# A change to a kernel

A Trainium2 kernel in Tile for eight cores. Each change is traced through the code before it is run; then its result is given, and at the end why.

## The inputs

From the reference program:

~~~python
D_MODEL = 1024
BATCH = 1
SEQ = 256
DEPTH = 4
MEM_LEN = 256
N_MIXERS = 3
MIX_W = 3 * D_MODEL // 4
XATTN_HEADS = 4
XATTN_W = D_MODEL - MIX_W
XATTN_HD = XATTN_W // XATTN_HEADS
DA_HD = 64
DA_HEADS = MIX_W // (2 * DA_HD)
Q_BLOCK = 128
N_BUCKETS = 32
MAX_DISTANCE = 128
HG_DK = 128
HG_HEADS = MIX_W // HG_DK
HG_DV = MIX_W // HG_HEADS
HG_CHUNK = 64
CONV_W = 3
D_FF = ((8 * D_MODEL // 3 + 255) // 256) * 256
LN_EPS = 1e-5
ALPHA = (2 * DEPTH) ** 0.25
BETA = (8 * DEPTH) ** -0.25
N_ATTN = (DEPTH + 2) // 3
N_HGRN = (DEPTH + 1) // 3
N_CONV = DEPTH // 3
ATTN_IN = 3 * MIX_W + XATTN_W
HGRN_IN = 5 * MIX_W + XATTN_W
CONV_IN = 3 * MIX_W + XATTN_W
kernel_name = 'hybrid_diffattn_hgrn2_shortconv_encoder'
_drawn_inputs = setup_float32
def setup_float32(seed: int = 0) -> dict:
    key = jax.random.key(0)
    ks = jax.random.split(key, 18)
    def nrm(k, shape, scale):
        return jax.random.normal(k, shape, jnp.float32) * scale
    return {
        'x': nrm(ks[0], (BATCH, SEQ, D_MODEL), 1.0),
        'mem': nrm(ks[1], (BATCH, MEM_LEN, D_MODEL), 1.0),
        'rel_bias': nrm(ks[2], (N_BUCKETS, DA_HEADS), 0.5),
        'attn_w_in': nrm(ks[3], (N_ATTN, D_MODEL, ATTN_IN), D_MODEL ** -0.5),
        'attn_lambda': nrm(ks[4], (N_ATTN, 4, DA_HD), 0.1),
        'attn_subln': 1.0 + nrm(ks[5], (N_ATTN, 2 * DA_HD), 0.02),
        'hgrn_w_in': nrm(ks[6], (N_HGRN, D_MODEL, HGRN_IN), D_MODEL ** -0.5),
        'hgrn_lower_bound': 1.0 + nrm(ks[7], (DEPTH, 2, MIX_W), 0.1),
        'hgrn_norm': 1.0 + nrm(ks[8], (N_HGRN, MIX_W), 0.02),
        'conv_w_in': nrm(ks[9], (N_CONV, D_MODEL, CONV_IN), D_MODEL ** -0.5),
        'conv_w': nrm(ks[10], (N_CONV, CONV_W, MIX_W), CONV_W ** -0.5),
        'mem_w_kv': nrm(ks[11], (DEPTH, D_MODEL, 2 * XATTN_W), D_MODEL ** -0.5),
        'w_o': nrm(ks[12], (DEPTH, D_MODEL, D_MODEL), BETA * D_MODEL ** -0.5),
        'ln_gain': 1.0 + nrm(ks[13], (DEPTH, 2, D_MODEL), 0.02),
        'ln_bias': nrm(ks[14], (DEPTH, 2, D_MODEL), 0.02),
        'ffn_w_up': nrm(ks[15], (DEPTH, D_MODEL, 2 * D_FF), D_MODEL ** -0.5),
        'ffn_conv': nrm(ks[16], (DEPTH, CONV_W, 2 * D_FF), CONV_W ** -0.5),
        'ffn_w_down': nrm(ks[17], (DEPTH, D_FF, D_MODEL), BETA * D_FF ** -0.5),
    }
def setup_float32(seed=0):
    import zlib
    import numpy as np
    out = dict(_drawn_inputs(seed))
    spreads = {}
    factors = {'attn_subln': 8.0, 'hgrn_lower_bound': 8.0, 'hgrn_norm': 25.421}
    for name, (base, spread) in spreads.items():
        noise = np.random.default_rng([zlib.crc32(name.encode()), seed]).standard_normal(out[name].shape)
        drawn = base * np.exp(spread * noise) if base else spread * noise
        out[name] = __import__('jax').numpy.asarray(drawn.astype(out[name].dtype))
    for name, factor in factors.items():
        out[name] = (out[name] * factor).astype(out[name].dtype)
    return out
def setup_inputs():
    return {k: jnp.asarray(v).astype(jnp.bfloat16) for k, v in setup_float32(0).items()}
~~~

## The kernel

This version passes the check below. Parts that the changes do not touch are left out, as marked.

~~~python
import math
import numpy as np
import ml_dtypes
import concourse.bass as bass
from concourse import mybir
BF = mybir.dt.bfloat16
F32 = mybir.dt.float32
A = mybir.AluOpType
AF = mybir.ActivationFunctionType
X = mybir.AxisListType.X
ALL = ("core_a", "core_b", "hbm")
GROUPS = [list(range(8))]
ALPHA = 8.0 ** 0.25
EPS = 1e-5
KINDS = [0, 1, 2, 0]
LB = ml_dtypes.bfloat16
LNEXP = "natural_log_exp_and_others"
def input_shard_spec():
    return {
        "mem_w_kv": (None, None, ALL),
        "w_o": (None, None, ALL),
        "ffn_w_down": (None, None, ALL),
    }
def _onehot_rel():
    rel = np.arange(511) - 255
    n = np.abs(rel)
    nf = np.maximum(n, 1).astype(np.float32)
    large = 8 + (np.log(nf / np.float32(8)) / np.float32(math.log(16.0)) * np.float32(8)).astype(np.int32)
    large = np.minimum(large, 15)
    b = np.where(rel > 0, 16, 0) + np.where(n < 8, n, large)
    oh = np.zeros((32, 512), np.float32)
    oh[b, np.arange(511)] = 1.0
    return oh
# ... lines 34 to 79 left out
def _pick():
    a = np.zeros((32, 2, 128), np.float32)
    a[0::2, 0] = 1
    a[1::2, 1] = 1
    return a
def _core_table():
    c = np.zeros((8, 128, 4, 96), np.float32)
    for r in range(8):
        for half in range(2):
            for d in range(64):
                c[r, half * 64 + d, r // 2, d] = 1
            for e in range(32):
                c[r, half * 64 + (r % 2) * 32 + e, r // 2, 64 + e] = 1
    return c.reshape(8, 128, 384)
def kernel(tc, ins, outs):
    nc = tc.nc
    ve, se, te, gp, sy = nc.vector, nc.scalar, nc.tensor, nc.gpsimd, nc.sync
# ... lines 97 to 101 left out
    ET = mybir.EngineType
    with ExitStack() as st:
        pool = st.enter_context(tc.sbuf_pool(name="sb", bufs=1))
        pp = st.enter_context(tc.psum_pool(name="ps", bufs=1))
        dp = st.enter_context(tc.tile_pool(name="dr", bufs=1, space=bass.MemoryType.DRAM))
        st.enter_context(tc.manual_schedule(engines={ET.PE, ET.DVE, ET.Activation}))
        cnt = [0]
        def T(shape, dt=BF, tag=None, bufs=None, name=None):
            cnt[0] += 1
            kw = {}
            if tag is not None:
                kw["tag"] = tag
                if bufs is not None:
                    kw["bufs"] = bufs
            return pool.tile(shape, dt, name=name or f"t{cnt[0]}", **kw)
        def PS(shape=(128, 512)):
            cnt[0] += 1
            return pp.tile(list(shape), F32, name=f"p{cnt[0]}", tag="b", bufs=7)
        def PT():
            cnt[0] += 1
            return pp.tile([128, 1024], BF, name=f"q{cnt[0]}", tag="b", bufs=7)
        junk = pp.tile([128, 512], F32, name="junk")
        def keep_warm(ns):
            for _ in range(int(ns / 187 + 0.5)):
                te.matmul(junk[:, 0:448], lhsT=cpk[:, 0:128], rhs=cpk[:], start=True, stop=True)
        def const(arr, name, dt=BF, eng=gp):
            t = nc.inline_tensor(arr.astype(LB) if dt == BF else arr.astype(np.float32), name=name)
            s = T(list(arr.shape), dt, name="c_" + name)
            eng.dma_start(out=s[:], in_=t[:])
            return s
        def dep(ins_, after, cls):
            if after is not None:
                tc.add_manual_dep(ins_.ins, after.ins.name,
                                  mybir.DependencyInfo(cls, mybir.DependencyReason.DATA), reason="order")
            return ins_
        def load(out_, in_, after=None, eng=sy, **kw):
            return dep(eng.dma_start(out=out_, in_=in_, **kw), after, mybir.DependencyClass.Sync)
# ... lines 139 to 144 left out
        def load_kv(a):
            load(wkv[:, 2 * a:2 * a + 2], ins["mem_w_kv"][2 * a:2 * a + 2].rearrange("l (p k) c -> p l k c", k=8))
# ... lines 147 to 152 left out
        se.dma_start(out=relcol[:], in_=ins["rel_bias"][:, bass.ds(sep_hd, 1)], allow_slow_non_contiguous=True)
# ... lines 154 to 160 left out
        def load_win(l, after=None):
            kind = KINDS[l]
            src = ins[("attn_w_in", "hgrn_w_in", "conv_w_in")[kind]][l // 3]
            nb = 5 if kind == 1 else 3
            w = T([128, 8, nb * 128 + 64], tag="win", bufs=2)
            win[l] = w
            def blk(j, after=after):
                load(w[:, :, j * 128:(j + 1) * 128],
                     src[:, bass.ds(hd * 128 + j * 768, 128)].rearrange("(k p) c -> p k c", p=128), after)
            def xblk(after=after):
                load(w[:, :, nb * 128:],
                     src[:, bass.ds((pid // 2) * 64 + nb * 768, 64)].rearrange("(k p) c -> p k c", p=128), after)
            return blk, xblk, nb
        def load_win_all(l, after=None):
            blk, xblk, nb = load_win(l, after)
            for j in range(nb):
                blk(j)
            xblk()
        def load_wo(l, after=None):
            wo[l] = T([128, 6, 128], tag="wo", bufs=2)
            load(wo[l][:], ins["w_o"][l, 0:768, :].rearrange("(r p) c -> p r c", p=128), after)
            wox[l] = T([128, 2, 128], tag="wox", bufs=2)
            load(wox[l][:], ins["w_o"][l, 768:1024, :].rearrange("(p a) c -> p a c", a=2), after)
        def load_up(l, after=None):
            wup[l] = T([128, 8, 704], tag="wup", bufs=2)
            for j in range(2):
                load(wup[l][:, :, j * 352:(j + 1) * 352],
                     ins["ffn_w_up"][l, :, bass.ds(pid * 352 + j * 2816, 352)].rearrange("(k p) c -> p k c", p=128), after)
        def load_dn(l, after=None):
            wdn[l] = T([128, 8, 3, 128], tag="wdn", bufs=1)
            src = ins["ffn_w_down"][l].rearrange("(r q) c -> q r c", r=8)
            load(wdn[l][:, :, 0:2, :], src[0:256].rearrange("(p i) r c -> p r i c", i=2), after)
            load(wdn[l][0:96, :, 2, :], src[256:352], after)
# ... lines 194 to 206 left out
        def loads_small():
            gp.dma_start(out=lamrow[:], in_=ins["attn_lambda"].rearrange("n a d -> (n a d)").partition_broadcast(128))
            gp.dma_start(out=rows[25:27], in_=ins["attn_subln"])
            for a, b, t, c in ((0, 8, ins["ln_gain"].rearrange("l j c -> (l j) c"), gpid),
                               (8, 16, ins["ln_bias"].rearrange("l j c -> (l j) c"), gpid),
                               (16, 24, ins["hgrn_lower_bound"].rearrange("l j c -> (l j) c"), ghd),
                               (24, 25, ins["hgrn_norm"], ghd),
                               (27, 30, ins["conv_w"][0], ghd)):
                gp.dma_start(out=rows[a:b], in_=t[:, bass.ds(c * 128, 128)])
            gp.dma_start(out=pick[:], in_=pick_d[:])
        def loads_1(after):
            blk0[1](after)
            blk0[0](2, after)
        def loads_2(after):
            load_wo(0, after)
            load(lnrows[0:8], ins["ln_gain"].rearrange("l j c -> (l j) c"), after)
            load(lnrows[8:16], ins["ln_bias"].rearrange("l j c -> (l j) c"), after)
            for j in range(2):
                load(cvrows[j * 12:(j + 1) * 12],
                     ins["ffn_conv"].rearrange("l t c -> (l t) c")[:, bass.ds(pid * 352 + j * 2816, 352)], after)
            load_up(0, after)
            load_kv(1)
# ... lines 229 to 258 left out
            def __init__(self, *dsts):
                self.dsts = dsts
                self.n = 0
            def __enter__(self):
                self.cm = tc.collective(replica_groups=GROUPS, shared_outs=list(self.dsts), sems=len(self.dsts))
                self.cc = self.cm.__enter__()
                self.incs = []
                return self
            def send(self, src, i, pattern="R p f -> S p R f", **kw):
                self.incs.append((i, self.cc.remote_dma_broadcast_einops(self.dsts[i], src, remote_sem=self.cc.sems[i], repeat=pattern, **kw)))
            def __exit__(self, *a):
                if a[0] is None:
                    for i, inc in self.incs:
                        self.cc.wait_inc(self.cc.sems[i], inc, acquire=[self.dsts[i]])
                return self.cm.__exit__(*a)
        def prep_mm(w, C, l, j, spans=None):
            g0 = (2 * l + j) * 264
            out_ = []
            for c0, c1 in spans or (((0, C),) if C <= 512 else ((512, C), (0, 512))):
                p = PS()
                for k in range(8):
                    te.matmul(p[:, 0:c1 - c0], lhsT=gbflat[:, g0 + k * 33:g0 + k * 33 + 128], rhs=w[:, k, c0:c1], start=(k == 0), stop=(k == 7))
                out_.append((p, c0, c1))
            return C, out_
        def prep_cp(a, corr=None):
            C, parts = a
            if corr is None:
                corr = T([33, C], tag=f"corr{C}", bufs=2)
            for p, c0, c1 in parts:
                se.copy(corr[:, c0:c1], p[0:33, 0:c1 - c0])
            return corr
        def prep_weights(*a):
            return prep_cp(prep_mm(*a))
# ... lines 292 to 310 left out
                def partials():
                    q = PS()
                    te.matmul(q[0:4, 0:256], lhsT=oneb[:, 0], rhs=zs[:, 0], start=True, stop=False)
                    te.matmul(q[0:4, 0:256], lhsT=oneb[:, 1], rhs=zs[:, 1], start=False, stop=True)
                    ve.tensor_scalar(hi[:], q[0:4, 0:256], lomask[:], None, A.mult)
                    ve.tensor_tensor(part[:], q[0:4, 0:256], hi[:], A.subtract)
                    ga.send(part[:], 0 if z is None else 1, "R p f -> S (R p) f")
# ... lines 318 to 327 left out
        def stats_pick(tot):
            p = PS()
            for j in range(2):
                te.matmul(p[:, j * 256:(j + 1) * 256], lhsT=pick[:, j], rhs=tot[:], start=True, stop=True)
            return p
        def stats_rest(p, zown, msr_too=True):
# ... lines 334 to 345 left out
            zc = T([128, 256], F32, tag="mean", bufs=2)
            def center():
                ve.tensor_tensor(zc[:], zown[:], p[:, 0:256], A.subtract)
            return zc, rstd, center
        def rstd_cols(rstd):
            p = PS()
            for b in range(2):
                te.matmul(p[:, b:b + 1], lhsT=rstd[0:1, b * 128:(b + 1) * 128], rhs=one11[:], start=True, stop=True)
            rc = T([128, 2], F32, tag="rc", bufs=2)
            se.copy(rc[:], p[:, 0:2])
            return rc
        def residual(zc, rstd, idx):
            t = T([128, 256], F32, tag="rt", bufs=2)
            ve.tensor_tensor(t[:], zc[:], rstd[:], A.mult)
            r = T([128, 256], F32, tag="res", bufs=2)
            ve.tensor_scalar(r[:], t[:], ag_own[:, idx:idx + 1], ag_own[:, 8 + idx:9 + idx], A.mult, A.add)
            if idx == 8:
                return r, None
            rg = T([128, 256], F32, tag="resg", bufs=2)
            ve.tensor_scalar(rg[:], r[:], prm[:, idx + 1:idx + 2], None, A.mult)
            return r, rg
        def main_t(dst, w, c0, c1, z, first, last, hook=None, at=4):
            for k in range(8):
                if k == at and hook is not None:
                    hook()
                m = te.matmul(dst, lhsT=w[:, k, c0:c1], rhs=z[:, k], start=(first and k == 0), stop=(last and k == 7))
                if k == 0:
                    m0 = m
            return m0
        def corr_t(dst, c0, c1, corr, last=True):
            te.matmul(dst, lhsT=corr[:, c0:c1], rhs=msr[:], start=False, stop=last)
        def main_r(dst, w, c0, c1, z, b, first, last):
            for k in range(8):
                te.matmul(dst, lhsT=z[:, k, b * 128:(b + 1) * 128], rhs=w[:, k, c0:c1], start=(first and k == 0), stop=(last and k == 7))
        def corr_r(dst, c0, c1, corr, b, last=True):
            te.matmul(dst, lhsT=msr[:, b * 128:(b + 1) * 128], rhs=corr[:, c0:c1], start=False, stop=last)
        def scaled(dst, src, rstd, s=1.0):
            if rstd is None:
                ve.tensor_scalar(dst, src, s, None, A.mult)
            elif s == 1.0:
                ve.tensor_tensor(dst, src, rstd[0:dst.shape[0]], A.mult)
            else:
                ve.scalar_tensor_tensor(dst, src, s, rstd[0:dst.shape[0]], A.mult, A.mult)
        class XA:
            def __init__(self, l):
                self.l = l
            def q(self, xp, rstd):
                self.xq = T([64, 256], tag="xq", bufs=1)
                scaled(self.xq[:], xp[0:64, 0:256], rstd, 0.125)
            def s(self):
                self.sp = PS()
                for b in range(2):
                    te.matmul(self.sp[:, b * 256:(b + 1) * 256], lhsT=self.xq[:, b * 128:(b + 1) * 128], rhs=kx[:, self.l], start=True, stop=True)
            def mx(self):
                self.nm = T([128, 2], F32, tag="xnm", bufs=1)
                ve.reduce_max(self.nm[:], self.sp[:].rearrange("p (b m) -> p b m", b=2), axis=X, negate=True)
            def ex(self, *bs):
                if 0 in bs or not bs:
                    self.sm = T([128, 2], F32, tag="xsm", bufs=1)
                    self.pr = T([128, 2, 256], tag="xpr", bufs=1)
                for b in bs or range(2):
                    se.activation(self.pr[:, b], self.sp[:, b * 256:(b + 1) * 256], AF.Exp, bias=self.nm[:, b:b + 1], accum_out=self.sm[:, b:b + 1])
            def dg(self):
                rs = T([128, 2], F32, tag="xrs", bufs=1)
                ve.reciprocal(rs[:], self.sm[:])
                self.d = T([128, 2, 128], tag="xdg", bufs=1)
                for b in range(2):
                    ve.tensor_scalar(self.d[:, b], ident, rs[:, b:b + 1], None, A.mult)
            def wt(self, two=False):
                self.wp = [PS(), PS()] if two else [PS()] * 2
                self.two = two
                for k in range(2):
                    c = 0 if two else k * 256
                    for b in range(2):
                        te.matmul(self.wp[k][:, c + b * 128:c + (b + 1) * 128], lhsT=self.pr[:, b, k * 128:(k + 1) * 128],
                                  rhs=self.d[:, b], start=True, stop=True)
            def cp(self, eng=None):
                self.w = T([128, 2, 256], tag="xwt", bufs=1)
                wv = self.w[:].rearrange("p k t -> p (k t)")
                if eng is se:
                    se.copy(wv, self.wp[0][:])
                elif eng is ve:
                    ve.tensor_copy(wv, self.wp[0][:])
                else:
                    ve.tensor_copy(self.w[:, 0], self.wp[0][:, 0:256])
                    se.copy(self.w[:, 1], self.wp[1][:, 0:256] if self.two else self.wp[0][:, 256:512])
            def o(self):
                self.op = PS()
                for m in range(2):
                    te.matmul(self.op[0:32, 0:256], lhsT=vx[:, self.l, m, :], rhs=self.w[:, m], start=(m == 0), stop=(m == 1))
            def fin(self, ga, i):
                xo = T([32, 256], tag="xo", bufs=2)
                c = se.copy(xo[:], self.op[0:32, 0:256])
                ga.send(xo[:], i, "R (p a) f -> S (R p) a f", sizes={"a": 2, "p": 16})
                return c
        def rms_sq(oT):
            sq = T([128, 256], tag="osq", bufs=1)
            se.activation(sq[:], oT, AF.Square)
            return sq
        def rms_mm(sq):
            p = PS()
            te.matmul(p[:, 0:256], lhsT=ones_e[:], rhs=sq[:], start=True, stop=True)
            return p
        def rms_fin(p, e):
            ln = T([128, 256], F32, tag="oln", bufs=1)
            se.activation(ln[:], p[:, 0:256], AF.Ln, bias=eps1[:, e:e + 1])
            r = T([128, 256], F32, tag="orstd", bufs=1)
            se.activation(r[:], ln[:], AF.Exp, scale=-0.5)
            return r
        corr_us = [None] * 4
        win3 = [None]
# ... lines 457 to 474 left out
        def prep_u(l, *spans):
            return prep_mm(wup[l], 704, l, 0, spans)
        def prep_u2(l, a):
            corr_us[l] = prep_cp(a, corr_us[l])
        SMALL, LARGE = (512, 704), (0, 512)
        ss3 = []
        def bias_mm():
            ss = [PS(), PS()]
            for m in range(2):
                for b in range(2):
                    te.matmul(ss[m][:, b * 256:(b + 1) * 256], lhsT=anti, rhs=biasT[:, (1 - b) * 128:(3 - b) * 128], start=(b == 0), stop=False)
            return ss
        def da_phase(l, z, tot, zown, corr, xall, oall):
# ... lines 488 to 493 left out
            if has:
                sps = []
            m0 = main_t(qk[:, 256:512], w, 128, 256, z, True, not has, (lambda: sps.append(stats_pick(tot))) if has else None)
            if has:
                sp = sps[0]
            main_t(qk[:, 0:256], w, 0, 128, z, not has, not has)
            ss = ss3 if has else bias_mm()
            if has:
# ... lines 502 to 506 left out
            def v_main():
                for b in range(2):
                    main_r(vp[:, b * 128:(b + 1) * 128], w, 256, 384, z, b, b == 0 or not has, not has)
            if has:
                zc, rstd, center = stats_rest(sp, zown)
                def qk_corr():
                    corr_t(qk[:, 256:512], 128, 256, corr, False)
                    corr_t(qk[:, 0:256], 0, 128, corr)
                main_t(xp[0:64, 0:256], w, 384, 448, z, True, False, qk_corr, 6)
            qT = T([128, 256], tag="qT", bufs=1)
            kT = T([128, 256], tag="kT", bufs=1)
            scaled(kT[:], qk[:, 256:512], rstd)
            scaled(qT[:], qk[:, 0:256], rstd, 0.125)
            if has:
                corr_t(xp[0:64, 0:256], 384, 448, corr)
                xa.q(xp, rstd)
            else:
                prep_kx(0, True)
            for m in range(2):
                for b in range(2):
                    te.matmul(ss[m][:, b * 256:(b + 1) * 256], lhsT=qT[m * 64:(m + 1) * 64, b * 128:(b + 1) * 128],
                              rhs=kT[m * 64:(m + 1) * 64], start=False, stop=(b == 1))
            sms = T([128, 2, 2], F32, tag="sm", bufs=2)
            rs = T([128, 2, 2], F32, tag="rs", bufs=2)
            dgs = T([128, 2, 2, 128], tag="dgs", bufs=1)
            prs = [T([128, 2, 256], tag="pr", bufs=2) for _ in range(2)]
            nms = [T([128, 2], F32, tag="nm", bufs=2) for _ in range(2)]
            def mx(m):
                ve.reduce_max(nms[m][:], ss[m][:].rearrange("p (b m) -> p b m", b=2), axis=X, negate=True)
            def ex(m):
                for b in range(2):
                    se.activation(prs[m][:, b], ss[m][:, b * 256:(b + 1) * 256], AF.Exp, bias=nms[m][:, b:b + 1], accum_out=sms[:, m, b:b + 1])
            def dgm(m):
                ve.reciprocal(rs[:, m], sms[:, m])
                for b in range(2):
                    if m:
                        ve.tensor_scalar(dgs[:, m, b], ident, rs[:, m, b:b + 1], neglam[:, n:n + 1], A.mult, A.mult)
                    else:
                        ve.tensor_scalar(dgs[:, m, b], ident, rs[:, m, b:b + 1], None, A.mult)
            mx(0)
            mx(1)
            ex(0)
            ex(1)
            v = T([128, 2, 128], tag="v", bufs=1)
            if has:
                xa.s()
                rc = rstd_cols(rstd)
                xa.mx()
                v_main()
                for b in range(2):
# ... lines 557 to 560 left out
            else:
                main_t(xp[0:64, 0:256], w, 384, 448, z, True, True)
                xa.q(xp, None)
                xa.s()
# ... lines 565 to 570 left out
            else:
                xa.mx()
            wp = [PS(), PS()]
            if has:
                pu_ = prep_u(l, (0, 256))
            for k in range(2):
                for b in range(2):
                    for m in range(2):
                        te.matmul(wp[k][:, b * 128:(b + 1) * 128], lhsT=prs[m][:, b, k * 128:(k + 1) * 128],
                                  rhs=dgs[:, m, b], start=(m == 0), stop=(m == 1))
            wt = T([128, 2, 256], tag="wT", bufs=1)
            ve.tensor_copy(wt[:, 0], wp[0][:, 0:256])
# ... lines 583 to 608 left out
            xa.o()
            with Gather(oall, xall) as ga:
                if not has:
                    ga.send(om[:], 0)
# ... lines 613 to 621 left out
            if has:
                center()
                prep_u2(l, pu_)
                prep_u2(l, prep_u(l, (256, 512), SMALL))
            return m0, zc, rstd
        def conv_phase(l, z, tot, zown, corr, xall, oall):
            w = win[l]
            xp = PS()
            sps = []
            m0 = main_t(xp[0:64, 0:256], w, 384, 448, z, True, False, lambda: sps.append(stats_pick(tot)))
            sp = sps[0]
            phase_loads(l, m0)
            ps2 = PS()
            gbp = PS()
            cv = PS()
            main_t(ps2[:, 0:256], w, 128, 256, z, True, False)
            zc, rstd, center = stats_rest(sp, zown)
            rsq = T([128, 256], F32, tag="chh", bufs=1)
            se.activation(rsq[:], rstd[:], AF.Square)
            xa = XA(l)
            main_t(ps2[:, 256:512], w, 256, 384, z, False, False, lambda: corr_t(xp[0:64, 0:256], 384, 448, corr))
            xa.q(xp, rstd)
            xa.s()
            corr_t(ps2[:, 0:256], 128, 256, corr, False)
            corr_t(ps2[:, 256:512], 256, 384, corr)
            xa.mx()
            gc = T([128, 256], F32, tag="cgc", bufs=1)
            ve.tensor_tensor(gc[:], ps2[:, 0:256], rsq[:], A.mult)
            ve.tensor_tensor(cpad[:, 1:257], ps2[:, 256:512], gc[:], A.mult)
            main_t(gbp[:, 0:256], w, 0, 128, z, True, False)
            corr_t(gbp[:, 0:256], 0, 128, corr)
            xa.ex()
            for t in range(3):
# ... lines 655 to 664 left out
            xa.o()
            center()
            with Gather(oall, xall) as ga:
                ga.send(om[:], 0)
                xa.fin(ga, 1)
            nonlocal_corr[0] = prep_cp(pb_, prep_cp(pa))
            return m0, zc, rstd
        nonlocal_corr = [None]
        def hgrn_phase(l, z, tot, zown, corr, xall, oall):
            w = win[l]
            fz = [PS(), PS()]
            for b in range(2):
                for k in range(8):
                    if b == 0 and k == 4:
                        sp = stats_pick(tot)
                    m = te.matmul(fz[b][:, 0:256], lhsT=z[:, k, b * 128:(b + 1) * 128], rhs=w[:, k, 384:640], start=(k == 0), stop=False)
                    if b == 0 and k == 0:
                        m0 = m
            phase_loads(l, m0)
            colp = PS()
            for b in range(2):
                te.matmul(colp[:, 2 * b:2 * b + 2], lhsT=tot[:, b * 128:(b + 1) * 128], rhs=pick[:, :, 0], start=True, stop=True)
            zc, rstd, center = stats_rest(sp, zown)
            col = T([128, 2, 2], F32, tag="fcol", bufs=1)
            ve.tensor_copy(col[:].rearrange("p b j -> p (b j)"), colp[:, 0:4])
            rc = T([128, 2], F32, tag="rc", bufs=2)
            ve.tensor_tensor(rc[:], col[:, :, 0], col[:, :, 0], A.mult)
            ve.tensor_tensor(rc[:], col[:, :, 1], rc[:], A.subtract)
            ve.tensor_scalar(rc[:], rc[:], 0.0, None, A.max)
            se.activation(rc[:], rc[:], AF.Ln, bias=eps1[:, 0:1])
            se.activation(rc[:], rc[:], AF.Exp, scale=-0.5)
            for b in range(2):
                corr_r(fz[b][:, 0:256], 384, 640, corr, b)
            qx = PS()
            main_t(qx[:, 0:256], w, 0, 128, z, True, False)
            corr_t(qx[:, 0:256], 0, 128, corr)
            xp = PS()
            main_t(xp[0:64, 0:256], w, 640, 704, z, True, False)
            corr_t(xp[0:64, 0:256], 640, 704, corr)
            xa = XA(l)
            lb1 = lbb[:, 2:4].rearrange("p d k -> p (d k)")
            lb0 = lbb[:, 0:2].rearrange("p d k -> p (d k)")
            zf = T([128, 2, 256], F32, tag="hth", bufs=1)
            e = T([128, 2, 256], F32, tag="hf", bufs=1)
            we = T([128, 2, 256], F32, tag="hu", bufs=1)
            ln1 = zf
            kk = T([128, 2, 256], tag="hk", bufs=1)
            lf = T([128, 2, 256], tag="hlf", bufs=1)
            qr = T([128, 2, 256], F32, tag="hq", bufs=1)
            qc = T([128, 2, 256], F32, tag="hqc", bufs=1)
            one = eps1[:, 2:3]
            for b in range(2):
                ve.tensor_scalar(zf[:, b], fz[b][:, 0:256], rc[:, b:b + 1], -9.98679, A.mult, A.max)
            for b in range(2):
                se.activation(e[:, b], zf[:, b], AF.Exp, scale=-1.0)
                ve.tensor_tensor(we[:, b], e[:, b], lb0, A.mult)
            for b in range(2):
                se.activation(ln1[:, b], e[:, b], AF.Ln, bias=one)
                se.activation(we[:, b], we[:, b], AF.Ln, bias=one)
                gp.tensor_tensor(e[:, b], e[:, b], lb1, A.mult)
            ve.tensor_tensor(qr[:, 0], qx[:, 0:256], rstd[:], A.mult)
            ve.tensor_scalar(qc[:, 0], qr[:, 0], -40.0, None, A.max)
            for b in range(2):
                ve.tensor_tensor(lf[:, b], we[:, b], ln1[:, b], A.subtract)
            for b in range(2):
                se.activation(ln1[:, b], ln1[:, b], AF.Exp, scale=-1.0)
            xa.q(xp, rstd)
            for b in range(2):
                ve.tensor_tensor(kk[:, b], e[:, b], ln1[:, b], A.mult)
            center()
            def sig(x):
                se.activation(x, x, AF.Exp, scale=-1.0)
                se.activation(x, x, AF.Ln, bias=one)
                se.activation(x, x, AF.Exp, scale=-1.0)
            E = T([128, 2, 2, 7, 128], tag="hE", bufs=1)
            def emm(d, b):
                lft = lf[:, b, d * 128:(d + 1) * 128]
                g0 = d * 1024
                p = PS()
                te.matmul(p[:, 0:128], lhsT=lft, rhs=gmat[:, g0 + b * 128:g0 + (b + 1) * 128], start=True, stop=True)
                te.matmul(p[:, 128:512], lhsT=lft, rhs=gmat[:, g0 + 256:g0 + 640], start=True, stop=True)
                p2 = PS()
                te.matmul(p2[:, 0:384], lhsT=lft, rhs=gmat[:, g0 + 640:g0 + 1024], start=True, stop=True)
                ef = E[:, d, b].rearrange("p l t -> p (l t)")
                def ex():
                    se.activation(ef[:, 0:512], p[:], AF.Exp)
                    se.activation(ef[:, 512:896], p2[:, 0:384], AF.Exp)
                return ex
            qs = T([128, 256], tag="hqs", bufs=1)
            kT = T([128, 2, 256], tag="hkT", bufs=1)
            QK = T([128, 2, 2, 4, 128], tag="big", bufs=2)
            M = E
            def qkfill(d, eng):
                hi, lo = (qs[:], kT[:, d]) if d == 0 else (kT[:, d], qs[:])
                for lvl, h in ((1, 64), (2, 32), (3, 16), (4, 8)):
                    for half, src in ((0, lo), (1, hi)):
                        eng.tensor_copy(QK[:, d, :, lvl - 1].rearrange("p b (n u h) -> p b u n h", u=2, h=h)[:, :, half],
                                        src.rearrange("p (b n u h) -> p b u n h", b=2, u=2, h=h)[:, :, half])
            def mmul(d, b):
                hi, lo = (qs[:], kT[:, d]) if d == 0 else (kT[:, d], qs[:])
                ve.tensor_tensor(M[:, d, b, 1:5].rearrange("p l t -> p (l t)"), E[:, d, b, 1:5].rearrange("p l t -> p (l t)"),
                                 QK[:, d, b].rearrange("p l t -> p (l t)"), A.mult)
                ve.tensor_tensor(M[:, d, b, 0], E[:, d, b, 0], (hi if b else lo)[:, b * 128:(b + 1) * 128], A.mult)
            def mmul56(d):
                for lvl, src in ((5, qs[:]), (6, kT[:, d])):
                    ve.tensor_tensor(M[:, d, :, lvl], E[:, d, :, lvl], src.rearrange("p (b t) -> p b t", b=2), A.mult)
            emm(0, 0)()
            sig(qc[:, 0])
            ex01 = emm(0, 1)
            pt = PT()
            for d in range(2):
                for b in range(2):
                    te.transpose(pt[:, d * 256 + b * 128:d * 256 + (b + 1) * 128], kk[:, b, d * 128:(d + 1) * 128], ident)
            ve.tensor_copy(kT[:].rearrange("p d t -> p (d t)"), pt[:, 0:512])
            xa.s()
            xa.mx()
            ve.tensor_tensor(qs[:], qr[:, 0], qc[:, 0], A.mult)
            ex01()
            emm(1, 0)()
            emm(1, 1)()
            xa.ex()
            ip = PS()
            for b in range(2):
                main_r(ip[:, b * 128:(b + 1) * 128], w, 128, 256, z, b, b == 0, False)
                corr_r(ip[:, b * 128:(b + 1) * 128], 128, 256, corr, b, b == 1)
            gp_ = PS()
            main_t(gp_[:, 0:256], w, 256, 384, z, True, False)
            corr_t(gp_[:, 0:256], 256, 384, corr)
            win3[0] = load_win(3)
            win3[0][0](1)
            qkfill(1, gp)
            qkfill(0, ve)
            mmul(0, 0)
            mmul(0, 1)
            mmul56(0)
            mmul(1, 0)
            mmul(1, 1)
            mmul56(1)
            ve.tensor_tensor(qr[:, 1], gp_[:, 0:256], rstd[:], A.mult)
            ve.tensor_scalar(qc[:, 1], qr[:, 1], -40.0, None, A.max)
            vd = T([128, 2, 128], tag="v", bufs=1)
            for b in range(2):
                se.mul(vd[:, b], ip[:, b * 128:(b + 1) * 128], rc[:, b:b + 1])
            sig(qc[:, 1])
            gs = T([128, 256], F32, tag="hgs", bufs=1)
            xa.dg()
            at = PS()
            atv = at[:].rearrange("p (s t) -> p s t", s=2)
            te.matmul(at[:], lhsT=zeros[:], rhs=gmat[:, 0:512], start=True, stop=True)
            dgp = PS()
            dgv = dgp[:, 0:384].rearrange("p (b l t) -> p b l t", b=2, l=6)
            for d in range(2):
                for b in range(2):
                    for i, (la, lb_) in enumerate(((3, 3), (4, 4), (6, 5))):
                        for j in range(4):
                            sl = slice(j * 32, (j + 1) * 32)
                            te.matmul(dgv[sl, b, d * 3 + i], lhsT=M[:, d, b, la, sl], rhs=M[:, d, b, lb_, sl],
                                      start=True, stop=True, tile_position=(0, j * 32))
                for b in range(2):
                    for lvl, h in ((1, 64), (2, 32)):
                        for n in range(64 // h):
                            lo = slice(n * 2 * h, n * 2 * h + h)
                            hi = slice(n * 2 * h + h, (n + 1) * 2 * h)
                            s_, t_ = (lo, hi) if d == 0 else (hi, lo)
                            te.matmul(atv[s_, b, b * 128 + t_.start:b * 128 + t_.stop], lhsT=M[:, d, b, lvl, s_],
                                      rhs=M[:, d, b, lvl, t_], start=True, stop=True,
                                      tile_position=(0, s_.start))
                if d == 0:
                    te.matmul(atv[:, 0, 128:256], lhsT=M[:, 0, 0, 0], rhs=M[:, 0, 1, 0], start=True, stop=True)
                else:
                    te.matmul(atv[:, 1, 0:128], lhsT=M[:, 1, 1, 0], rhs=M[:, 1, 0, 0], start=True, stop=True)
            xa.wt()
            dm = T([128, 2, 6, 32], F32, tag="hdm", bufs=1)
            for b in range(2):
                ve.tensor_tensor(dm[:, b], dgv[:, b], dmask.rearrange("p (l t) -> p l t", l=6), A.mult)
            ds_ = T([128, 2, 32], F32, tag="hds", bufs=1)
            ve.reduce_sum(ds_[:], dm[:].rearrange("p b l t -> p b t l"), axis=X)
            aT = T([128, 2, 256], tag="wT", bufs=1)
            se.copy(aT[:].rearrange("p s t -> p (s t)"), at[:])
            aT4 = aT[:].rearrange("p s (u t) -> p (s u) t", u=2)
            for j in range(4):
                sl = slice(j * 32, (j + 1) * 32)
                ve.tensor_copy(aT4[sl, 0::3, j * 32:(j + 1) * 32], ds_[sl])
            xa.cp(ve)
            ve.scalar_tensor_tensor(gs[:], qr[:, 1], prm[:, 24:25], qc[:, 1], A.mult, A.mult)
            o = PS()
            for b in range(2):
                te.matmul(o[:, 0:256], lhsT=vd[:, b], rhs=aT[:, b], start=(b == 0), stop=(b == 1))
            sq = rms_sq(o[:, 0:256])
            t = T([128, 256], F32, tag="ho", bufs=1)
            ve.tensor_tensor(t[:], o[:, 0:256], gs[:], A.mult)
            rp = rms_mm(sq)
            xa.o()
            r = rms_fin(rp, 1)
            om = T([128, 256], tag="om", bufs=2)
            ve.tensor_tensor(om[:], t[:], r[:], A.mult)
            with Gather(oall, xall) as ga:
                xa.fin(ga, 1)
                ga.send(om[:], 0)
            return m0, zc, rstd
        xT = T([128, 8, 256], tag="z", bufs=2)
        memT = T([128, 8, 256], tag="zsq", bufs=1)
        def transpose_in(dst, src, major):
            for b in range(2):
                for a in range(2):
                    pt = PT()
                    for k in range(4 * a, 4 * a + 4):
                        s = src[:, b, k::8] if major else src[:, b, k * 128:(k + 1) * 128]
                        te.transpose(pt[:, (k % 4) * 128:(k % 4 + 1) * 128], s, ident)
                    (ve.tensor_copy if a == 0 else se.copy)(dst[:, 4 * a:4 * a + 4, b * 128:(b + 1) * 128],
                                                            pt[:, 0:512].rearrange("p (k s) -> p k s", k=4))
        kvT = T([128, 2, 256])
        kvall = [T([128, 8, 256], tag="big", bufs=2), None]
        bv = T([1, 512])
        biasT = T([128, 384])
        def kv_mm(l, p=None):
            p = p or PS()
            h = (l % 2) * 64
            for k in range(8):
                te.matmul(p[h:h + 64, 0:256], lhsT=wkv[:, l, k, :],
                          rhs=memT[:, k], start=(k == 0), stop=(k == 7), tile_position=(0, h))
            return p
        def kv_part(a):
            return ve.tensor_copy(kvT[:, a], kv_mm(2 * a + 1, kv_mm(2 * a))[:, 0:256])
        transpose_in(memT, memin, True)
        keep_warm(600)
        with Gather(kvall[0][:]) as ga:
            pb = PS()
            te.matmul(pb[0:1, :], lhsT=relcol[:], rhs=oneh[:], start=True, stop=True)
# ... lines 894 to 898 left out
        loads_small()
        transpose_in(xT, xin, False)
        loads_2(kvc)
        kx = T([64, 4, 256])
        vx = T([128, 4, 2, 32])
        def prep_kx(l, early=False):
            h = (l % 2) * 64
            kv = kvall[l // 2]
            p = PS()
            for s in range(4):
                te.matmul(p[0:64, 0:256], lhsT=csel[h:h + 64, s, 0:64], rhs=kv[h:h + 64, s], start=(s == 0), stop=(s == 3))
            for m in range(2):
                for s in range(4):
                    te.matmul(p[:, 256 + m * 32:288 + m * 32], lhsT=kv[h:h + 64, 4 + s, m * 128:(m + 1) * 128],
                              rhs=csel[h:h + 64, s, 64:96], start=(s == 0), stop=(s == 3))
            (se.copy if early else ve.tensor_copy)(kx[:, l], p[0:64, 0:256])
            se.copy(vx[:, l].rearrange("p m e -> p (m e)"), p[:, 256:320])
# ... lines 916 to 923 left out
        def params():
            pt = PT()
            te.transpose(pt[:, 0:32], rows[:], ident[0:32, 0:32])
            ve.tensor_copy(prm[:], pt[:, 0:32])
            ve.reduce_max(lbm[:], prm[:, 16:24].rearrange("p (l d) -> p d l", d=2), axis=X, negate=True)
            for n in range(2):
                li = 0.8 - 0.6 * math.exp(-0.3 * (3 * n))
                ve.tensor_scalar(sub_s[:, n:n + 1], prm[:, 25 + n:26 + n], 1.0 - li, None, A.mult)
        def params_lam():
            lprod = T([128, 2, 2, 64], F32)
            ve.tensor_tensor(lprod[:], lamrow[:, :, 0::2, :], lamrow[:, :, 1::2, :], A.mult)
            lsum = T([128, 4], F32)
            ve.reduce_sum(lsum[:], lprod[:].rearrange("p n a d -> p (n a) d"), axis=X)
            lexp = T([128, 4], F32)
            se.activation(lexp[:], lsum[:], AF.Exp)
            for n in range(2):
                li = 0.8 - 0.6 * math.exp(-0.3 * (3 * n))
                ve.tensor_tensor(neglam[:, n:n + 1], lexp[:, 2 * n + 1:2 * n + 2], lexp[:, 2 * n:2 * n + 1], A.subtract)
                ve.tensor_scalar(neglam[:, n:n + 1], neglam[:, n:n + 1], -li, None, A.add)
        def params_late():
            ve.tensor_scalar(ag_own[:], prm[:, 0:16], ALPHA, None, A.mult)
            se.mul(res0[:], xT[:, bass.ds(sep, 1), :].rearrange("p a s -> p (a s)"), ALPHA)
            ve.tensor_scalar(resg0[:], res0[:], prm[:, 0:1], None, A.mult)
            ve.tensor_tensor(lomask[:], ident[0:4, 2:3], ident[0:4, 3:4], A.add)
# ... lines 948 to 962 left out
        onesf = T([128, 128], F32, name="onesf")
        gp.memset(onesf[:], 1.0)
        lbm = T([128, 2], F32)
        def params_hgrn():
# ... lines 967 to 969 left out
            for d in range(2):
                se.activation(lbe[:, d * 4:(d + 1) * 4], lbv[:, d], AF.Exp, bias=lbm[:, d:d + 1], accum_out=lbs[:, d:d + 1])
            yield
            ve.reciprocal(lbs[:], lbs[:])
# ... lines 974 to 980 left out
        def params_hgrn_mm():
            p = PS()
            for j in range(4):
                te.matmul(p[:, j * 128:(j + 1) * 128], lhsT=onesf[:], rhs=lbd[:, j], start=True, stop=True)
            se.copy(lbb[:].rearrange("p j c -> p (j c)"), p[:])
        def mk_diag(l, eng=gp):
            dg = T([128, 3, 2, 3, 128], tag="diag", bufs=1)
            for i in range(3):
                pc = 96 if i == 2 else 128
                for j in range(1 if i == 1 else 2):
                    for t in range(3):
                        c = j * 12 + l * 3 + t
                        eng.tensor_scalar(dg[0:pc, i, j, t], ident[0:pc], cvT[0:pc, i, c:c + 1], None, A.mult)
            return dg
        gmat = T([128, 2048])
        gmat_d = nc.inline_tensor(_segment_matrices().astype(LB), name="gmat")
        z, tot, corr, zown, res, resg = xT, None, None, None, res0, resg0
        for l in range(4):
# ... lines 999 to 1028 left out
            def fill(partials):
                if l < 3:
                    a = prep_u(l, (0, 256))
                    partials()
                    prep_u2(l, a)
                    prep_u2(l, prep_u(l, (256, 512), *((SMALL,) if l == 0 else ())))
                    if l == 0:
                        params_hgrn_mm()
                else:
                    keep_warm(500)
                    partials()
                    keep_warm(400)
# ... lines 1041 to 1047 left out
            def sls(i):
                return [slice(j * 352 + i, j * 352 + 256, 2) if i < 2 else slice(j * 352 + 256, j * 352 + 352) for j in range(2)]
            def up_main(i, js=(0, 1), hook=None):
                pc = 96 if i == 2 else 128
                if js[0] == 0 or i == 2:
                    pus.append(PS())
                pu = pus[i + (1 if i == 2 and js[0] else 0)]
                first = None
                if i == 2:
                    te.matmul(pu[0:pc, js[0] * 256:(js[0] + 1) * 256], lhsT=corr_us[l][:, sls(i)[js[0]]], rhs=msr[:], start=True, stop=False)
                for j in js:
                    for k in range(8):
                        if k == (5 if i == 2 else 4) and hook is not None:
                            hook()
                            hook = None
                        m = te.matmul(pu[0:pc, j * 256:(j + 1) * 256], lhsT=wup[l][:, k, sls(i)[j]], rhs=z2[:, k],
                                      start=(j == 0 and i < 2 and k == 0), stop=(i == 2 and k == 7))
                        if j == 0 and k == 0:
                            first = m
                return first
            def up_corr(i, js=(0, 1)):
                pc = 96 if i == 2 else 128
                for j in js:
                    d = pus[i + (j if i == 2 else 0)][0:pc, j * 256:(j + 1) * 256]
                    te.matmul(d, lhsT=corr_us[l][:, sls(i)[j]], rhs=msr[:], start=False, stop=(j == 1 or i == 2))
            def up_scale(i, js=(0, 1)):
                pc = 96 if i == 2 else 128
                for j in js:
                    d = pus[i + (j if i == 2 else 0)][0:pc, j * 256:(j + 1) * 256]
                    ve.tensor_tensor(up[0:pc, i * 2 + j, 1:257], d, rstd[0:pc], A.mult)
            def conv2(j):
                pv = PS()
                for t in range(3):
                    te.matmul(pv[0:96, 0:256], lhsT=dg[0:96, 2, j, t, 0:96], rhs=up[0:96, 4 + j, t:t + 256], start=(t == 0), stop=(t == 2))
                return pv
            def up_conv(i, js=(0, 1)):
                pc = 128
                pv = PS()
                for j in js:
                    for t in range(3):
                        te.matmul(pv[0:pc, j * 256:(j + 1) * 256], lhsT=dg[0:pc, i, j, t, 0:pc], rhs=up[0:pc, i * 2 + j, t:t + 256],
                                  start=(t == 0), stop=(t == 2))
                sa = T([128, 256], F32, tag="sa", bufs=2)
                se.activation(sa[0:pc], pv[0:pc, 0:256], AF.Silu)
                return sa, pv[:, 256:512]
            def dve_conv(i):
                dv = T([128, 256], F32, tag="dv", bufs=2)
                c = 12 + l * 3
                u = up[:, i * 2 + 1]
                se.activation(dv[:], u[:, 0:256], AF.Copy, scale=cvT[:, i, c:c + 1])
                for t in (1, 2):
                    ve.scalar_tensor_tensor(dv[:], u[:, t:t + 256], cvT[:, i, c + t:c + t + 1], dv[:], A.mult, A.add)
                return dv
            def up_gate(i, sa, pv, ga):
                pc = 96 if i == 2 else 128
                gt = T([128, 256], tag="gt", bufs=3)
                g_ = ve.tensor_tensor(gt[0:pc], sa[0:pc], pv[0:pc], A.mult)
                ga.send(gt[0:pc], i)
                return g_
# ... lines 1107 to 1121 left out
            up_main(1, (0,))
            zc, rstd, center = stats_rest(sp, zown)
            se.preload_act_table_set("silu_and_others")
            with Gather(gall[:, 0], gall[:, 1], gall[0:96, 2]) as ga:
                up_corr(0)
                up_scale(0)
# ... lines 1128 to 1228 left out
~~~

## The check

Each version is built for the chip and then run in the instruction-level simulator with its race detector on. The run must end, and the outputs must be finite and agree with the reference within bounds. A version can fail by a data race, a semaphore race, a deadlock, NaN or inf, wrong values, a read of memory that it has not written, or a refusal by the build. The simulator fills memory that was never written with NaN and refuses most reads of bytes that still belong to an earlier tile. Tile gives a tile its slot at its first write; tiles of one tag take their slots in the order in which the code first writes them, while other ready work may be reordered; a deadlock over slots is found when the kernel is built. The race detector takes semaphore waits and drains, with what follows from them, as order. Queue order serves between TensorE's matmuls and transposes, except in the row-tile case below; on another engine it does not order a compute instruction's write after an earlier compute instruction's read, whatever the distance. It also counts as data races, when nothing orders them, two engines on one PSUM bank and 32-partition quadrant, reads included; two matmuls from different row tiles of one tiling mode into one bank and quadrant; and two Pool instructions in which different Q7 cores both read or both write the same 16 partitions, the cores being counted from each operand's start partition. A wait on an engine's compute instruction covers its earlier compute instructions. Most reads of SBUF or PSUM bytes last written under another tensor's name are refused, padding included.

## Change 1, to the kernel above

~~~diff
--- before.py
+++ after.py
@@ -701,6 +701,9 @@
             xp = PS()
             main_t(xp[0:64, 0:256], w, 640, 704, z, True, False)
             corr_t(xp[0:64, 0:256], 640, 704, corr)
+            gp_ = PS()
+            main_t(gp_[:, 0:256], w, 256, 384, z, True, False)
+            corr_t(gp_[:, 0:256], 256, 384, corr)
             xa = XA(l)
             lb1 = lbb[:, 2:4].rearrange("p d k -> p (d k)")
             lb0 = lbb[:, 0:2].rearrange("p d k -> p (d k)")
@@ -722,20 +725,24 @@
                 se.activation(ln1[:, b], e[:, b], AF.Ln, bias=one)
                 se.activation(we[:, b], we[:, b], AF.Ln, bias=one)
                 gp.tensor_tensor(e[:, b], e[:, b], lb1, A.mult)
+            center()
             ve.tensor_tensor(qr[:, 0], qx[:, 0:256], rstd[:], A.mult)
             ve.tensor_scalar(qc[:, 0], qr[:, 0], -40.0, None, A.max)
             for b in range(2):
                 ve.tensor_tensor(lf[:, b], we[:, b], ln1[:, b], A.subtract)
-            for b in range(2):
-                se.activation(ln1[:, b], ln1[:, b], AF.Exp, scale=-1.0)
             xa.q(xp, rstd)
-            for b in range(2):
-                ve.tensor_tensor(kk[:, b], e[:, b], ln1[:, b], A.mult)
-            center()
-            def sig(x):
-                se.activation(x, x, AF.Exp, scale=-1.0)
-                se.activation(x, x, AF.Ln, bias=one)
-                se.activation(x, x, AF.Exp, scale=-1.0)
+            ve.tensor_tensor(qr[:, 1], gp_[:, 0:256], rstd[:], A.mult)
+            def sig(x, n):
+                if n == 1:
+                    se.activation(x, x, AF.Ln, bias=one)
+                else:
+                    se.activation(x, x, AF.Exp, scale=-1.0)
+            for n in range(3):
+                sig(qc[:, 0], n)
+                if n < 2:
+                    se.activation(ln1[:, n], ln1[:, n], AF.Exp, scale=-1.0)
+                    ve.tensor_tensor(kk[:, n], e[:, n], ln1[:, n], A.mult)
+            ve.tensor_scalar(qc[:, 1], qr[:, 1], -40.0, None, A.max)
             E = T([128, 2, 2, 7, 128], tag="hE", bufs=1)
             def emm(d, b):
                 lft = lf[:, b, d * 128:(d + 1) * 128]
@@ -769,7 +776,6 @@
                 for lvl, src in ((5, qs[:]), (6, kT[:, d])):
                     ve.tensor_tensor(M[:, d, :, lvl], E[:, d, :, lvl], src.rearrange("p (b t) -> p b t", b=2), A.mult)
             emm(0, 0)()
-            sig(qc[:, 0])
             ex01 = emm(0, 1)
             pt = PT()
             for d in range(2):
@@ -777,35 +783,31 @@
                     te.transpose(pt[:, d * 256 + b * 128:d * 256 + (b + 1) * 128], kk[:, b, d * 128:(d + 1) * 128], ident)
             ve.tensor_copy(kT[:].rearrange("p d t -> p (d t)"), pt[:, 0:512])
             xa.s()
-            xa.mx()
             ve.tensor_tensor(qs[:], qr[:, 0], qc[:, 0], A.mult)
             ex01()
             emm(1, 0)()
             emm(1, 1)()
-            xa.ex()
-            ip = PS()
-            for b in range(2):
-                main_r(ip[:, b * 128:(b + 1) * 128], w, 128, 256, z, b, b == 0, False)
-                corr_r(ip[:, b * 128:(b + 1) * 128], 128, 256, corr, b, b == 1)
-            gp_ = PS()
-            main_t(gp_[:, 0:256], w, 256, 384, z, True, False)
-            corr_t(gp_[:, 0:256], 256, 384, corr)
-            win3[0] = load_win(3)
-            win3[0][0](1)
             qkfill(1, gp)
             qkfill(0, ve)
             mmul(0, 0)
             mmul(0, 1)
             mmul56(0)
+            xa.mx()
             mmul(1, 0)
             mmul(1, 1)
             mmul56(1)
-            ve.tensor_tensor(qr[:, 1], gp_[:, 0:256], rstd[:], A.mult)
-            ve.tensor_scalar(qc[:, 1], qr[:, 1], -40.0, None, A.max)
+            xa.ex()
+            ip = PS()
+            for b in range(2):
+                main_r(ip[:, b * 128:(b + 1) * 128], w, 128, 256, z, b, b == 0, False)
+                corr_r(ip[:, b * 128:(b + 1) * 128], 128, 256, corr, b, b == 1)
+            win3[0] = load_win(3)
+            win3[0][0](1)
             vd = T([128, 2, 128], tag="v", bufs=1)
             for b in range(2):
                 se.mul(vd[:, b], ip[:, b * 128:(b + 1) * 128], rc[:, b:b + 1])
-            sig(qc[:, 1])
+            sig(qc[:, 1], 0)
+            sig(qc[:, 1], 1)
             gs = T([128, 256], F32, tag="hgs", bufs=1)
             xa.dg()
             at = PS()
@@ -837,19 +839,22 @@
             dm = T([128, 2, 6, 32], F32, tag="hdm", bufs=1)
             for b in range(2):
                 ve.tensor_tensor(dm[:, b], dgv[:, b], dmask.rearrange("p (l t) -> p l t", l=6), A.mult)
-            ds_ = T([128, 2, 32], F32, tag="hds", bufs=1)
-            ve.reduce_sum(ds_[:], dm[:].rearrange("p b l t -> p b t l"), axis=X)
+            ds_ = T([128, 2, 32], tag="hds", bufs=1)
+            with nc.allow_low_precision("attention weights are bf16"):
+                ve.reduce_sum(ds_[:], dm[:].rearrange("p b l t -> p b t l"), axis=X)
             aT = T([128, 2, 256], tag="wT", bufs=1)
             se.copy(aT[:].rearrange("p s t -> p (s t)"), at[:])
-            aT4 = aT[:].rearrange("p s (u t) -> p (s u) t", u=2)
-            for j in range(4):
-                sl = slice(j * 32, (j + 1) * 32)
-                ve.tensor_copy(aT4[sl, 0::3, j * 32:(j + 1) * 32], ds_[sl])
+            sig(qc[:, 1], 2)
             xa.cp(ve)
             ve.scalar_tensor_tensor(gs[:], qr[:, 1], prm[:, 24:25], qc[:, 1], A.mult, A.mult)
             o = PS()
             for b in range(2):
-                te.matmul(o[:, 0:256], lhsT=vd[:, b], rhs=aT[:, b], start=(b == 0), stop=(b == 1))
+                for j in range(4):
+                    sl = slice(j * 32, (j + 1) * 32)
+                    te.matmul(o[:, b * 128 + j * 32:b * 128 + (j + 1) * 32], lhsT=vd[sl, b], rhs=ds_[sl, b], start=(b == 0 and j == 0), stop=False,
+                              tile_position=(j * 32, 0))
+            for b in range(2):
+                te.matmul(o[:, 0:256], lhsT=vd[:, b], rhs=aT[:, b], start=False, stop=(b == 1))
             sq = rms_sq(o[:, 0:256])
             t = T([128, 256], F32, tag="ho", bufs=1)
             ve.tensor_tensor(t[:], o[:, 0:256], gs[:], A.mult)
~~~

### Trace

1. The hunks in order, no judgement.
- Hunk 1: the `gp_` projection (tag `b`, 7 slots, with `w` columns 256:384) moves up, directly after `xp`.
- Hunk 2: `center()` moves up. `qr[:, 1]` is computed early. `sig` is split into three passes, interleaved on ScalarE with the `ln1` exponentials and on VectorE with `kk`. The clamp of `qc[:, 1]` moves up.
- Hunk 3: the old `sig(qc[:, 0])` after `emm(0, 0)()` goes.
- Hunk 4: `xa.mx()` moves behind `mmul56(0)`; `xa.ex()` and `ip` move behind `mmul56(1)`. `load_win(3)` follows `ip`. Two passes of `sig(qc[:, 1], n)` follow `vd`.
- Hunk 5: `ds_` becomes bf16 under `allow_low_precision`. The four copies into `aT4` go. `sig(qc[:, 1], 2)` lands after the copy to `aT`. Eight matmuls with `tile_position=(j * 32, 0)` write `o` before the two full ones.

2. Does the earlier `gp_` run out of PSUM slots? First writes go: fz0, sp (at k=4 of b=0), fz1, colp, qx, xp, gp_, which is 7 tiles. Supposing slots go in turn, tile 8 is `p` of `emm(0, 0)` and would need fz0 released; its reader is the `zf` op, early on VectorE. Tile 9 would need sp, last read by `center()`, which stands ahead of `emm`. Tiles 10 to 13 would need fz1, colp, qx and xp, read by `zf`, the `col` copy, `qr[:, 0]` and `xa.q`, all earlier. Tile 14 (`p` of `emm(1, 0)`) would need gp_, and its reader `ve.tensor_tensor(qr[:, 1], gp_[:, 0:256], ...)` also stands earlier on VectorE.

3. Later tiles, still supposing slots in turn: 15 to 18 (two of `emm(1, ·)`'s remaining three, the third, and `ip`) would need the E tiles of d=0, freed by `emm(0, 0)()` and `ex01()`. 19 (`at`) would need `pt`, freed by the `kT` copy. 20 (`dgp`) would need the XA score tile, freed by `xa.ex()`. That waits for `xa.mx()` on VectorE, behind `mmul(0, ·)`, which waits for E of d=0 and for QK. None of these waits for `dgp`. 21 to 24 follow tiles freed by the `emm(1, ·)` exponentials and `vd`. No cycle is found.

4. Does the split sigmoid keep its values? Trip n=0: Exp on `qc[:, 0]`, then Exp on `ln1[:, 0]`, then `kk[:, 0]`. n=1: Ln with bias one, then `ln1[:, 1]` and `kk[:, 1]`. n=2: final Exp, no `kk`. That is Exp, Ln, Exp as before. `lf` reads `ln1` before it is overwritten: the VectorE `lf` ops precede in the code, and Tile's tracking makes the ScalarE write wait. `e` is finished by the GpSimd multiply before `kk`, a tracked dependency.

5. `qc[:, 1]` is clamped before its first pass behind `vd`; passes 0, 1 and 2 all precede `gs` in the code. ScalarE reaches pass 2 after the `aT` copy, which needs only TensorE's `at`. This closes without a cycle.

6. Does `load_win(3)` overwrite weights still in use? Tag `win` has two slots, so layer 3 takes layer 1's slot, read in this phase. The last read of `w` is now `ip`, and the load still stands behind it.

7. Is bf16 `ds_` legal? `reduce_sum` stands inside `nc.allow_low_precision`, reads fp32 SBUF and writes bf16 SBUF. Both operands of the new matmuls are then bf16: `vd[sl, b]` is [32, 128] and `ds_[sl, b]` is [32, 32]. They start at partitions 0, 32, 64 and 96, matching the row position `j * 32`; the output starts at partition 0, matching column position 0. The operands fit the Trainium skill's tile-position rule from the TensorE page.

8. Are the sums right? `at` is zeroed by the `zeros` matmul, and its levels 1 and 2 and the cross-block part lie outside the 32×32 diagonal blocks. Without the copies the diagonal of `aT` stays zero, and the new matmuls add `vd[sl, b]ᵀ · ds_[sl, b]` at columns b*128 + j*32. The old `aT4[sl, 0::3, ...]` named exactly (s=0, u=0) and (s=1, u=1), so the same terms.

9. Flags: only b=0, j=0 has `start=True`, which clears the bits of the 2 KiB bank on all four quadrants. The other seven find clear bits on their own 32 columns and overwrite; the full ones then accumulate over columns 0:256. In program order the arithmetic is right.

10. Are the eight ordered? Trips: b=0, j=0 is row tile 0, columns 0:32; b=0, j=1 is row tile 32, columns 32:64; b=0, j=3 is row tile 96, columns 96:128; b=1, j=0 returns to row tile 0, columns 128:160. Each has K=32 and M=128, so one 32×128 tiling mode with four row tiles. Each writes partitions 0 to 127 of the single bank of `o`, hence all four quadrants.

11. Could something lie between j=0 and j=1? The lines issue back to back on TensorE; both wait at most for `vd`, `ds_` and the slot of `o`, with no wait on each other. Tile gives two TensorE instructions queue order only. The Trainium skill's PSUM page says different row tiles may not access one bank at the same time, that software must synchronise them, and that such writes raise a collision at four or more fp32 columns; here there are 32. Disjoint columns do not help, since the unit is bank × quadrant.

12. Do the older tiled matmuls contrast? `dgv` uses `tile_position=(0, j * 32)`: one row tile, different column tiles, different quadrants. The `qT[m * 64:...]` products use two row tiles but put m=0 and m=1 in separate banks `ss[0]` and `ss[1]`. Only the new loop joins several row tiles of one tiling mode in one bank.

13. Left out: `stats_rest` and `phase_loads`, partly; the finding does not lean on them. Weighing: slots, values, flags and operand rules hold on the printed lines, so the build should finish. The conflict on `o` between row tiles 0 and 32 holds on every schedule, as no wait separates them. The forecast is that the race detector reports a PSUM conflict at the `tile_position=(j * 32, 0)` matmuls.

Verdict before the run: it fails with a data race (chance of passing: 4 in 100).

### Result

The version failed with a data race.

~~~text
concourse.bass_interp.WorkerRaceCondition: Worker process crashed during simulation: 1 (exit code 1), 2 (exit code 1), 3 (exit code 1), 4 (exit code 1), 5 (exit code 1), 6 (exit code 1), 7 (exit code 1), 8 (exit code 1)
Worker 1 raised bass_rust.PsumBankConflict: PSUM bank conflict (core 0): PE WRITE(p225_1160) and the earlier PE WRITE(p225_1160) both use PSUM bank 3, partitions 0-31, and nothing orders them: the earlier instruction is PE instruction #946 and engine PE is only synchronized with PE instructions through #922. PSUM collision: two Tensor Engine matmuls from different row tiles (stationary operands at SBUF partitions 0 and 32, tiling mode 32x128) write the same PSUM bank quadrant (partitions 0-127 and 0-127) without ordering. The PE array runs different row tiles of one tiling mode concurrently; o [cut]
Prior Instruction I-1161 :  PE Matmult wait:S[DVE_88]>=155 out=[dt.float32@p225_1160_set:[[512, 128], [1, 32]]] in=[dt.bfloat16@t222_1152_set:[[64, 32], [1, 32]], dt.bfloat16@t214_1068_set:[[256, 32], [1, 128]]] start_tensor_calc=True stop_tensor_calc=False tile_size=(32, 128) tile_position=(0, 0) ldweights=False  layer=timed_kernel
Current Instruction I-1162 :  PE Matmult out=[dt.float32@p225_1160_set+32:[[512, 128], [1, 32]]] in=[dt.bfloat16@t222_1152_set+2048:[[64, 32], [1, 32]], dt.bfloat16@t214_1068_set+8192:[[256, 32], [1, 128]]] start_tensor_calc=False stop_tensor_calc=False tile_size=(32, 128) tile_position=(32, 0) ldweights=False  layer=timed_kernel
Prior Instruction Traceback:
File "kernel.py", line 1010, in kernel
m0, zc, rstd = hgrn_phase(l, z, tot, zown, corr, xall[:], oall[:])
File "kernel.py", line 854, in hgrn_phase
te.matmul(o[:, b * 128 + j * 32:b * 128 + (j + 1) * 32], lhsT=vd[sl, b], rhs=ds_[sl, b], start=(b == 0 and j == 0), stop=False,
~~~

## Trying a fix

Step 11 found it: I-1161 and I-1162 are trips b=0, j=0 and j=1, from row tiles 0 and 32, both writing bank 3 of `o` in mode 32x128. The repair must use one row tile; adding `ds_` into `at` through identity columns does so without copies.

~~~diff
--- before.py
+++ after.py
@@ -843,4 +843,9 @@
             with nc.allow_low_precision("attention weights are bf16"):
                 ve.reduce_sum(ds_[:], dm[:].rearrange("p b l t -> p b t l"), axis=X)
+            for b in range(2):
+                for j in range(4):
+                    sl = slice(j * 32, (j + 1) * 32)
+                    te.matmul(atv[sl, b, b * 128 + j * 32:b * 128 + (j + 1) * 32], lhsT=ident[:, sl], rhs=ds_[:, b],
+                              start=True, stop=True, tile_position=(0, j * 32))
             aT = T([128, 2, 256], tag="wT", bufs=1)
             se.copy(aT[:].rearrange("p s t -> p (s t)"), at[:])
@@ -850,10 +855,5 @@
             o = PS()
             for b in range(2):
-                for j in range(4):
-                    sl = slice(j * 32, (j + 1) * 32)
-                    te.matmul(o[:, b * 128 + j * 32:b * 128 + (j + 1) * 32], lhsT=vd[sl, b], rhs=ds_[sl, b], start=(b == 0 and j == 0), stop=False,
-                              tile_position=(j * 32, 0))
-            for b in range(2):
-                te.matmul(o[:, 0:256], lhsT=vd[:, b], rhs=aT[:, b], start=False, stop=(b == 1))
+                te.matmul(o[:, 0:256], lhsT=vd[:, b], rhs=aT[:, b], start=(b == 0), stop=(b == 1))
             sq = rms_sq(o[:, 0:256])
             t = T([128, 256], F32, tag="ho", bufs=1)
~~~

All tiled writes to `at` now start at row 0, like those of `dgv`. Identity columns place each bf16 block unchanged on the zeroed diagonal, so both `o` matmuls sum the old terms. The copy to `aT` now waits for `ds_`, whose chain never waits for that copy. No PSUM tile is added. The remaining risk is a later race or bound that the first crash hid, which weighs little. Chance of passing: 87 in 100.

The patched version passed the check.

The run confirms the patched version in the simulator; it was not run on a chip. The patch cures the fault: no tiled write goes to `o`, and those to `at` keep row 0. "The repair must use one row tile" is false: separate banks or a wait would also do. The definition of `ident` is left out, so its shape is read from its uses. Given up are the direct products into `o` and the chance to copy `at` before `ds_` is ready.

## Why change 1 failed

The Trainium skill's PSUM page gives the rule: different row tiles may not write one bank and quadrant at the same time, and software must order them. Before the change the diagonal was copied into `aT`, so both products into `o` ran over all 128 rows.

On a chip. The PSUM page measures error 1004 for such writes at four or more fp32 columns, and here there are 32, so a chip would be harmed. This kernel on a chip: not run.

The trace in hindsight. The forecast was right, and steps 10 and 11 decided it.

Step 3 is false in "21 to 24 follow tiles freed by the `emm(1, ·)` exponentials and `vd`". With slots in turn, as step 2 supposes, 21 to 24 follow 14 to 17, all four of them tiles of `emm(1, ·)`; tile 18 is `ip`, freed by `vd`, and would be wanted by tile 25.

Step 2 rests partly on `stats_rest`, and step 6 on unseen load order. The patched version was built and ran to the end, which settles the slot doubts. It keeps the moved `gp_` and `center()`, the split `sig` and the bf16 `ds_`, so step 4, the order of the passes in step 5 and the bf16 `ds_` of step 7 hold in the simulator as far as this run tests them. The row-tiled operands of step 7 are gone from the patched version, and its copy to `aT` now also waits for `ds_`.

To carry over. When a product is split into matmuls with different row positions in `tile_position`, check that no two from different row tiles of one tiling mode write one PSUM bank and quadrant without a wait between them, even in disjoint columns.
